# A change to a kernel

A Trainium2 kernel in raw Bass. Each change is traced through the code before it is run; then its result is given, and at the end why.

## The inputs

From the reference program:

~~~python
D_MODEL = 1024
BATCH = 1
SEQ = 256
DEPTH = 1
DEC_BATCH = 8
DEC_SEQ = 4
PAST_LEN = 256
PAGE_SIZE = 128
HEAD_DIM = 64
H_A = 8
HKV_A = 1
G_A = H_A // HKV_A
H_IDX = 8
D_IDX = 64
TOPK_A_MAX = 256
H_B = 8
HKV_B = 2
G_B = H_B // HKV_B
MOBA_BLOCK = 256
TOPK_B = 3
D_FF = 2752
ROPE_THETA = 10000.0
EPS = 1e-6
Q_BLOCK = 128
W_QA = H_A * HEAD_DIM
W_KA = HKV_A * HEAD_DIM
W_VA = HKV_A * HEAD_DIM
W_QI = H_IDX * D_IDX
W_KI = D_IDX
W_WI = H_IDX
W_QB = H_B * HEAD_DIM
W_KB = HKV_B * HEAD_DIM
W_VB = HKV_B * HEAD_DIM
N_IN = W_QA + W_KA + W_VA + W_QI + W_KI + W_WI + W_QB + W_KB + W_VB + 2 * D_MODEL
kernel_name = "hybrid_dsa_moba_macaron_step"
_drawn_inputs = setup_inputs
def setup_inputs(seed: int = 0) -> dict:
    key = jax.random.key(seed)
    ks = jax.random.split(key, 32)
    n_pages = PAST_LEN // PAGE_SIZE
    n_used = DEC_BATCH * n_pages
    n_pool = n_used + n_used // 4
    def nrm(k, shape, scale=1.0):
        return jax.random.normal(k, shape, jnp.float32) * scale
    def gain(k, shape):
        return 1.0 + 0.01 * jax.random.normal(k, shape, jnp.float32)
    page_table = jax.random.permutation(ks[7], n_pool)[:n_used].reshape(DEC_BATCH, n_pages).astype(jnp.int32)
    return {
        "x_prompt": nrm(ks[0], (BATCH, SEQ, D_MODEL)),
        "x_sample": nrm(ks[1], (DEC_BATCH, DEC_SEQ, D_MODEL)),
        "cache_k_a": nrm(ks[2], (DEPTH, n_pool, PAGE_SIZE, HKV_A, HEAD_DIM)),
        "cache_v_a": nrm(ks[3], (DEPTH, n_pool, PAGE_SIZE, HKV_A, HEAD_DIM)),
        "cache_kidx_a": nrm(ks[4], (DEPTH, n_pool, PAGE_SIZE, D_IDX)),
        "cache_k_b": nrm(ks[5], (DEPTH, n_pool, PAGE_SIZE, HKV_B, HEAD_DIM)),
        "cache_v_b": nrm(ks[6], (DEPTH, n_pool, PAGE_SIZE, HKV_B, HEAD_DIM)),
        "page_table": page_table,
        "ffn1_norm": gain(ks[8], (DEPTH, D_MODEL)),
        "ffn1_w_in": nrm(ks[9], (DEPTH, D_MODEL, 2 * D_FF), D_MODEL ** -0.5),
        "ffn1_w_out": nrm(ks[10], (DEPTH, D_FF, D_MODEL), D_FF ** -0.5),
        "mix_norm": gain(ks[11], (DEPTH, D_MODEL)),
        "w_in": nrm(ks[12], (DEPTH, D_MODEL, N_IN), D_MODEL ** -0.5),
        "q_norm_a": gain(ks[13], (DEPTH, HEAD_DIM)),
        "k_norm_a": gain(ks[14], (DEPTH, HEAD_DIM)),
        "q_norm_b": gain(ks[15], (DEPTH, HEAD_DIM)),
        "k_norm_b": gain(ks[16], (DEPTH, HEAD_DIM)),
        "gate_bias": nrm(ks[17], (DEPTH, 2 * D_MODEL), 0.01),
        "w_up_a": nrm(ks[18], (DEPTH, H_A * HEAD_DIM, D_MODEL), (H_A * HEAD_DIM) ** -0.5),
        "w_up_b": nrm(ks[19], (DEPTH, H_B * HEAD_DIM, D_MODEL), (H_B * HEAD_DIM) ** -0.5),
        "w_out": nrm(ks[20], (DEPTH, D_MODEL, D_MODEL), D_MODEL ** -0.5),
        "ffn2_norm": gain(ks[21], (DEPTH, D_MODEL)),
        "ffn2_w_in": nrm(ks[22], (DEPTH, D_MODEL, 2 * D_FF), D_MODEL ** -0.5),
        "ffn2_w_out": nrm(ks[23], (DEPTH, D_FF, D_MODEL), D_FF ** -0.5),
    }
def setup_inputs(seed=0):
    import zlib
    import numpy as np
    out = dict(_drawn_inputs(seed))
    spreads = {}
    factors = {'ffn1_norm': 7.722,
     'mix_norm': 4.898,
     'q_norm_a': 52.953,
     'k_norm_a': 32.371,
     'q_norm_b': 56.998,
     'k_norm_b': 22.032,
     'gate_bias': 64.0,
     'ffn2_norm': 42.088}
    for name, (base, spread) in spreads.items():
        noise = np.random.default_rng([zlib.crc32(name.encode()), seed]).standard_normal(out[name].shape)
        drawn = base * np.exp(spread * noise) if base else spread * noise
        out[name] = __import__('jax').numpy.asarray(drawn.astype(out[name].dtype))
    for name, factor in factors.items():
        out[name] = (out[name] * factor).astype(out[name].dtype)
    return out
~~~

## The kernel

This version passes the check below. Parts that the changes do not touch are left out, as marked.

~~~python
from contextlib import ExitStack
import numpy as np
import concourse.bass as bass
from concourse import mybir
F32 = mybir.dt.float32
F32R = mybir.dt.float32r
BF16 = mybir.dt.bfloat16
I32 = mybir.dt.int32
ALU = mybir.AluOpType
ACT = mybir.ActivationFunctionType
AX = mybir.AxisListType.X
P = 128
EPS = 1e-6
ROPE_THETA = 10000.0
NEG = -float(2.0 ** 100)
TAKEN = -3.0e38
TAKEN_LIMIT = -2.0e38
NP_TOK, N_SEQ, N_NEW = 256, 8, 4
NS_TOK = N_SEQ * N_NEW
N = NP_TOK + NS_TOK
PAST = 256
PAGE = 128
NPG = PAST // PAGE
HD = 64
HEADS = 8
TOPK_PROMPT = NP_TOK // 4
TOPK_SAMPLE = (PAST + N_NEW) // 4
NK_S = PAST + NS_TOK
D = 1024
KB = D // P
DFF = 2752
FB = -(-DFF // P)
FTAIL = DFF - (FB - 1) * P
NR, NU = 6, 4
AHEAD = NU
C_ID, C_SWAP, C_BLK, C_ONE = 0, P, 2 * P, 3 * P
C_COS, C_SIN = 4 * P, 4 * P + N
C_CAUSAL = C_SIN + N
C_MASKS = C_CAUSAL + 2 * P
C_EXP = C_MASKS + NK_S
C_EXPT = C_EXP + 2 * P
C_HSEL = C_EXPT + 2 * NS_TOK
C_ALL = C_HSEL + HEADS
def shape_constants():
    c = np.zeros((P, C_ALL), np.float32)
    half = HD // 2
    inv = (np.float32(ROPE_THETA) ** (-np.arange(half, dtype=np.float32) / np.float32(half))).astype(np.float32)
    pos = np.concatenate([np.arange(NP_TOK), np.tile(PAST + np.arange(N_NEW), N_SEQ)]).astype(np.float32)
    ang = (pos[None, :] * inv[:, None]).astype(np.float32)
    c[:, C_COS:C_COS + N] = np.tile(np.cos(ang), (4, 1))
    c[:, C_SIN:C_SIN + N] = np.tile(np.concatenate([-np.sin(ang), np.sin(ang)]), (2, 1))
# ... lines 52 to 68 left out
def weight_plan():
    units, first = [], {}
# ... lines 71 to 93 left out
    qa, ka, va = 0, wq, wq + wk
    qi = va + wk
    ki = qi + wq
    wi = ki + wk
    qb = wi + HEADS
    kb_ = qb + wq
    vb = kb_ + 2 * HD
    ga = vb + 2 * HD
    def project(*cols):
        units.append((KB, sum(w for w, _ in cols), [(0, P, 0, KB, sum(w for w, _ in cols[:i]), w, "w_in", 0, at)
                                                    for i, (w, at) in enumerate(cols)]))
    for m in range(4):
        project((P, qi + m * P))
    project((HD, ka), (HD, ka))
    project((HD, ki), (HD, ki))
    project((P, kb_))
    project((P, vb))
    project((HD, va), (HEADS, wi))
    for m in range(4):
        project((HD, qb + m * HD), (HD, qb + (m + 4) * HD))
    for m in range(4):
        project((P, qa + m * P))
    for m in range(16):
        project((P, ga + m * P))
# ... lines 118 to 125 left out
    return units, first
def packed_weights(weights):
    units, _ = weight_plan()
    out = np.zeros((len(units), P, KB, P), np.float32)
    for v, (_, _, pieces) in enumerate(units):
        for p0, np_, k0, nk, c0, w, name, r0, s0 in pieces:
            piece = weights[name][r0:r0 + nk * np_, s0:s0 + w].reshape(nk, np_, w)
            out[v, p0:p0 + np_, k0:k0 + nk, c0:c0 + w] = piece.transpose(1, 0, 2)
    return out
U_QI, U_KA, U_KI, U_KB, U_VB, U_VW, U_QB, U_QA, U_GATE, U_END = 0, 4, 5, 6, 7, 8, 9, 13, 17, 33
NORMED = [U_KA, U_KB] + list(range(U_QB, U_QA + 4))
LAST_QUERY = {U_KB: 0, U_QB + 3: 1, U_QA + 3: 2}
ROTATED = [u for u in range(U_GATE) if u not in (U_VB, U_VW)]
GAIN_OF = {U_KA: 41, U_KB: 43} | {u: 42 for u in range(U_QB, U_QB + 4)} | {u: 40 for u in range(U_QA, U_QA + 4)}
GAIN_ROWS = 44
T_VB, T_VA, T_WI, T_ALL = 0, 2 * HD, 3 * HD, 3 * HD + HEADS
X_PARTS = ((0, 2), (2, 4), (4, KB))
WARM = 16
Y_PARTS = ((0, 4), (4, 6), (6, 7), (7, KB))
IDX, MOBA, DSA = 0, 1, 2
N_STEPS = 24
STEPS_OF_SLOT = {12 + i: [2 * i, 2 * i + 1] for i in range(4)} | {17 + 2 * i: [8 + 2 * i, 9 + 2 * i] for i in range(8)}
TOK_SLOT, SCORE_SLOT = 11, 16
ROT_DELAY = 3
SEARCH_SLOT, SEARCH_STEPS = 20, 3
def step_kind(m):
    kind, a = divmod(m, 8)
    return (kind, 1, a) if a < 4 else (kind, 0, a - 4) if a < 6 else (kind, 2, a - 6)
def step_heads(form, i):
    return (i % 2, [i - i % 2, i - i % 2 + 1], 2 * P) if form == 1 else (i, [0, 1, 2, 3], P)
def out_group(m):
    kind, form, i = step_kind(m)
    g = (kind - 1) * 3 + {1: 0, 0: 1, 2: 2}[form]
    return g, i == {1: 3, 0: 1, 2: 1}[form]
def build(nc, a, o):
    units, first = weight_plan()
    ctx = ExitStack()
    with ctx:
        sems = {}
        def sem(name):
            sems[name] = ctx.enter_context(nc.semaphore(name))
            return sems[name]
        here = [-(-nc.sbuf_base // 128) * 128]
        def sb(name, shape, dt=F32, at=None):
            size = int(np.prod(shape[1:])) * (2 if dt == BF16 else 4)
            where = here[0] if at is None else at
            t = nc.alloc_sbuf_tensor_at(name, shape, dt, offset=where)
            if at is None:
                here[0] += -(-size // 32) * 32
            return t, where
        def new(name, shape, dt=F32):
            return sb(name, shape, dt)[0]
# ... lines 178 to 188 left out
        qi, _ = sb("qi", [P, 4, N], at=blk(0))
# ... lines 190 to 196 left out
        kv, _ = sb("kv", [P, 5, N], at=blk(36))
        roots, _ = sb("roots", [P, 2, N], at=blk(41))
# ... lines 199 to 202 left out
        mhi, _ = sb("mhi", [P, KB, N], F32R, at=blk(36))
        mlo, _ = sb("mlo", [P, KB, N], F32R, at=at_kt)
# ... lines 205 to 209 left out
        gains = new("gains", [P, GAIN_ROWS])
# ... lines 211 to 230 left out
        nmax = new("nmax", [P, 4 * N_STEPS])
        rsum = new("rsum", [P, 4 * N_STEPS])
        rinv = new("rinv", [P, 4 * N_STEPS])
        wi_p = new("wi_p", [P, 2, HEADS])
        wsel = new("wsel", [P, 2, HEADS])
        wcol = new("wcol", [P, 2])
        wexp = new("wexp", [P, 2, NS_TOK])
        assert here[0] <= nc.sbuf_usable_end, (here, nc.sbuf_usable_end)
        ps = [ctx.enter_context(nc.psum_tensor(f"ps{i}", [P, 512], F32)) for i in range(8)]
        zloc = ([qi[:, i, :] for i in range(4)] + [kv[:, i, :] for i in range(5)]
                + [qb[:, i, :] for i in range(4)] + [qa[:, i, :] for i in range(4)])
        KT_OF = {IDX: 0, MOBA: 1, DSA: 2}
        Q_OF = {IDX: qi, MOBA: qb, DSA: qa}
        K_OF = {IDX: kv[:, 1, :], MOBA: kv[:, 2, :], DSA: kv[:, 0, :]}
        c_ = lambda at, n, rows_=P: cst[0:rows_, at:at + n]
        raw_in = [sem(f"raw_in{i}") for i in range(NR)]
        (first_in, second_in, consts_in, gains_in, ptab_in, pages_in, out_done) = [sem(s) for s in
            "first_in second_in consts_in gains_in ptab_in pages_in out_done".split()]
        x_in = [sem(f"x_in{i}") for i in range(len(X_PARTS))]
# ... lines 250 to 252 left out
        w_hi, w_lo, unit_done = [sem(s) for s in "w_hi w_lo unit_done".split()]
        first_hi, first_lo, x_squared = [sem(s) for s in "first_hi first_lo x_squared".split()]
        (gate_scaled, silu_done, pair_free, prod_ready, h_hi, h_lo, down_evac) = [sem(s) for s in
            "gate_scaled silu_done pair_free prod_ready h_hi h_lo down_evac".split()]
        (z_ready, zsq_ready, zg_ready, zms_done, zroot_ready, zrstd_ready, zn_ready) = [sem(s) for s in
            "z_ready zsq_ready zg_ready zms_done zroot_ready zrstd_ready zn_ready".split()]
        swapped, rot_ready, rot_cos, z_final = [sem(s) for s in "swapped rot_ready rot_cos z_final".split()]
        (tok_T, tok_ready, va2_ready, wi_ready, wexp_ps, wexp_ready) = [sem(s) for s in
            "tok_T tok_ready va2_ready wi_ready wexp_ps wexp_ready".split()]
        qz_zero, qz_ready = [sem(s) for s in "qz_zero qz_ready".split()]
        (logits_done, max_done, soft_done, rinv_ready, probs_ready, probsT_done, probsT_ready) = [sem(s) for s in
            "logits_done max_done soft_done rinv_ready probs_ready probsT_done probsT_ready".split()]
        pv_done, out_hi, out_lo = [sem(s) for s in "pv_done out_hi out_lo".split()]
        idx_acc, score_ps, score_ready, sel_ready = [sem(s) for s in "idx_acc score_ps score_ready sel_ready".split()]
        (up_b_done, sig_ready, a_gated, b_gated, m_scaled, m_hi, m_lo, o_evac) = [sem(s) for s in
            "up_b_done sig_ready a_gated b_gated m_scaled m_hi m_lo o_evac".split()]
        dve_chain, pool_chain = [sem(s) for s in "dve_chain pool_chain".split()]
        LOOP_UNITS, LOOP_PAIRS = 12, 6
        G_LOOPS = FB // 2 // 3
        G_HEAD = 2
        D_LOOPS = D // P // 4
        FIRST_HALF = KB // 2
        PAGE_DMAS = 16 * 7 * N_SEQ * NPG
        MS_AFTER = (2, 1)
        SQUARES = (KB // 2, KB // 2 + 1, KB // 2 + 2)
        MS_BANK = (7, 0, 7)
        BANKS_FREE = 3
        DOWN_FREE = 3
        UP_A_BANK = (0, 1, 4, 5)
        UP_B_BANK = (7, 6, 2, 3)
        def landed(v):
            return 16 * (v // NR + 1)
        LANDED_A_TURN = 16 * (LOOP_UNITS // NR)
        def x_part(k):
            return next(i for i, (a_, b_) in enumerate(X_PARTS) if a_ <= k < b_)
        def index_among(u, those):
            return those.index(u)
        def sample_columns(ap, kind, s):
            order = "p (b s m t) -> p s m b t" if kind == MOBA else "p (b m s t) -> p s m b t"
            return ap.rearrange(order, b=N_SEQ, m=4, s=2, t=N_NEW)[:, s]
        def z_bank(u):
            return (6, 7, 1, 2)[u] if u < 4 else 6 + u % 2
        def last_of_bank(u):
            return u - 2 if u >= 6 else u - 4
        def out_views(t, bank, kind, form):
            if form < 2:
                return [(t[:, :, form * P:(form + 1) * P], bank[:, :].rearrange("p (m q) -> p m q", m=4))]
            halves = [slice(s * HD, (s + 1) * HD) for s in range(2)]
            return [(t[h, :, NP_TOK:N].rearrange("p m (b t) -> p m b t", t=N_NEW),
                     sample_columns(bank[h, 0:2 * P], kind, s)) for s, h in enumerate(halves)]
        block = ctx.enter_context(nc.Block())
        @block.sync
        def _(sp):
            def load_x(i):
                k0, k1 = X_PARTS[i]
                sp.dma_start(x[:, k0:k1, :], a["x"][:, k0:k1, :]).then_inc(x_in[i], 16)
            def load(v, it=None):
                at = 0 if it is None else LOOP_UNITS * it
                if v >= NR:
                    sp.wait_ge(w_hi, v - NR + 1 + at)
                    sp.wait_ge(w_lo, v - NR + 1 + at)
                nk = units[v][0]
                src = a["weights"][v] if it is None else a["weights"][bass.ds(v + at, 1)].rearrange("u p k c -> (u p) k c")
                if v == 0:
                    half = slice(0, FIRST_HALF)
                    sp.dma_start(raw[:, 0, half, :], src[:, half, :]).then_inc(first_in, 16)
                    load_x(0)
                    load_x(1)
                    sp.dma_start(raw[:, 1, half, :], a["weights"][1][:, half, :]).then_inc(second_in, 16)
                    half = slice(FIRST_HALF, KB)
                    sp.dma_start(raw[:, 0, half, :], src[:, half, :]).then_inc(raw_in[0], 16)
                    load_x(2)
                elif v == 1:
                    half = slice(FIRST_HALF, KB)
                    sp.dma_start(raw[:, 1, half, :], src[:, half, :]).then_inc(raw_in[1], 16)
                else:
                    sp.dma_start(raw[:, v % NR, 0:nk, :], src[:, 0:nk, :]).then_inc(raw_in[v % NR], 16)
            for f in (1, 2):
                g0, d0 = first[f"G{f}"], first[f"D{f}"]
# ... lines 332 to 335 left out
                        load(v, it)
                for v in range(g0 + G_LOOPS * LOOP_UNITS, d0):
                    load(v)
                with sp.Fori(0, D_LOOPS) as it:
                    for v in range(d0, d0 + LOOP_UNITS):
                        load(v, it)
                if f == 1:
                    for v in range(first["P"], first["G2"]):
                        load(v)
            for k0, k1 in Y_PARTS:
                sp.wait_ge(down_evac, DOWN_FREE + KB + k1)
                sp.dma_start(o["y"][:, k0:k1, :], x[:, k0:k1, :]).then_inc(out_done, 16)
            sp.wait_ge(out_done, 16 * (5 + len(Y_PARTS)))
        @block.gpsimd
        def _(pool):
            pool_ops = [0]
            def squares(r, ready, base):
                n = pool_ops[0]
                for k in range(KB + 1):
                    if k < KB:
# ... lines 356 to 358 left out
                        dst = sq_block[k % 2] if k else ssq
                        nc.gpsimd.tensor_tensor(dst, x[:, k, :], x[:, k, :], ALU.mult).then_inc(pool_chain, 1)
                    if k >= 2:
                        pool.wait_ge(pool_chain, n + 2 * k - 2)
# ... lines 363 to 365 left out
            for k in range(0, KB, 2):
                pool.wait_ge(x_squared, k + 2)
                nc.gpsimd.tensor_tensor(sq[:, k, :], sq[:, k, :], sq[:, k + 1, :], ALU.add).then_inc(squares_ready, 1)
            nc.gpsimd.dma_start(ptab[:], a["page_table"].rearrange("a b -> (a b)")[None, :]).then_inc(ptab_in, 16)
            pool.wait_ge(ptab_in, 16)
            n_pool = a["cache_v_a"].shape[0]
# ... lines 372 to 381 left out
            def sample_queries(kind):
                if kind == IDX:
                    nc.gpsimd.memset(qz[:], 0.0).then_inc(qz_zero, 1)
                    pool.wait_ge(qz_zero, 1)
                for s in range(2):
                    half = slice(s * HD, (s + 1) * HD)
                    dst = sample_columns(qz[half, kind, :], kind, s)
                    src = Q_OF[kind][half, :, NP_TOK:N].rearrange("p m (b t) -> p m b t", t=N_NEW)
                    nc.gpsimd.tensor_copy(dst, src).then_inc(qz_ready, 1)
                    pool.wait_ge(qz_ready, 2 * kind + s + 1)
            def weigh(m):
                kind, form, i = step_kind(m)
                nh, w = {1: (2, 2 * P), 0: (4, P), 2: (1, NK_S)}[form]
                pool.wait_ge(rinv_ready, m - 7)
                pool.wait_ge(soft_done, m + 1)
                pv = probs[:, m % 2, 0:nh * w].rearrange("p (h k) -> p h k", h=nh)
                r = rinv[:, 4 * m:4 * m + nh].unsqueeze(2).to_broadcast([P, nh, w])
                nc.gpsimd.tensor_tensor(pv, pv, r, ALU.mult).then_inc(probs_ready, 1)
            for u in range(U_END):
                if u - 1 != NORMED[-1]:
# ... lines 402 to 404 left out
                if u - ROT_DELAY in ROTATED:
                    i = index_among(u - ROT_DELAY, ROTATED)
                    z = zloc[u - ROT_DELAY]
                    pool.wait_ge(swapped, i + 1)
                    nc.gpsimd.tensor_tensor(z, z, c_(C_COS, N), ALU.mult).then_inc(rot_cos, 1)
                    pool.wait_ge(rot_cos, i + 1)
                    pool.wait_ge(rot_ready, i + 1)
                    nc.gpsimd.tensor_tensor(z, z, rot_tmp[:, i % 2, :], ALU.add).then_inc(z_final, 1)
                    if u - ROT_DELAY in LAST_QUERY:
                        pool.wait_ge(z_final, i + 1)
                        sample_queries(LAST_QUERY[u - ROT_DELAY])
                if u - 1 == NORMED[-1]:
                    for m in STEPS_OF_SLOT.get(u, []):
                        weigh(m)
                if u - 1 in NORMED:
                    i = index_among(u - 1, NORMED)
                    pool.wait_ge(zg_ready, i + 1)
                    pool.wait_ge(zrstd_ready, i + 1)
                    nc.gpsimd.tensor_tensor(zloc[u - 1], zloc[u - 1], roots[:, i % 2, :], ALU.mult).then_inc(zn_ready, 1)
                if u == TOK_SLOT:
                    pool.wait_ge(tok_ready, 3)
                    for s in range(2):
                        nc.gpsimd.tensor_copy(va2[:, s * HD:(s + 1) * HD], tok[0:NS_TOK, 2, T_VA:T_WI]).then_inc(va2_ready, 1)
                        pool.wait_ge(va2_ready, s + 1)
            squares(2, o_evac, 0)
        @block.scalar
        def _(act):
            act.dma_start(gains[:], a["gain_cols"]).then_inc(gains_in, 16)
            def split_hi(v, it=0):
                nk, w, _ = units[v]
                act.wait_ge(raw_in[v % NR], landed(v) + LANDED_A_TURN * it)
                if v >= NU:
                    act.wait_ge(unit_done, v - NU + 1 + LOOP_UNITS * it)
                nc.scalar.activation(whi[:, v % NU, 0:nk, 0:w], raw[:, v % NR, 0:nk, 0:w], ACT.Copy)\
                    .then_inc(w_hi, 1)
            def first_split_hi(v, half):
                act.wait_ge(raw_in[v] if half else (first_in, second_in)[v], 16)
                ks = slice(half * FIRST_HALF, (half + 1) * FIRST_HALF)
                nc.scalar.activation(whi[:, v, ks, :], raw[:, v, ks, :], ACT.Copy).then_inc(w_hi if half else first_hi, 1)
            def square(k):
                nc.scalar.activation(sq[:, k, :], x[:, k, :], ACT.Square).then_inc(x_squared, 1)
            preloads = [0]
            act.wait_ge(masks_ready, 1)
            def preload(function):
                c = 5 + preloads[0]
                preloads[0] += 1
                nc.scalar.activation(eps_col[:, c:c + 1], eps_col[:, 0:1], function)
            def root(r):
                act.wait_ge(ms_done, r + 1)
                nc.scalar.activation(rms, ps[MS_BANK[r]][:, 0:N], ACT.Sqrt, bias=eps_col[:, 0:1]).then_inc(root_ready, 1)
            def norm_hi(r, k, it=0):
                if r == 0:
                    act.wait_ge(x_in[x_part(k)], 16)
                elif r == 1:
                    act.wait_ge(down_evac, DOWN_FREE + k + 1 + 4 * it)
                else:
                    act.wait_ge(o_evac, k + 1)
                at = slice(k, k + 1) if isinstance(it, int) else bass.ds(4 * it + k, 1)
                g = slice(KB * r + k, KB * r + k + 1) if isinstance(it, int) else bass.ds(4 * it + KB * r + k, 1)
                nc.scalar.activation(nhi[:, at, :], x[:, at, :], ACT.Copy, scale=gains[:, g]).then_inc(n_hi, 1)
# ... lines 465 to 502 left out
            def gate_up(f):
                for p in range(G_HEAD):
                    pair(f, p)
                with act.Fori(0, G_LOOPS) as it:
                    for p in range(G_HEAD, G_HEAD + LOOP_PAIRS):
                        pair(f, p, it)
                for p in range(G_HEAD + G_LOOPS * LOOP_PAIRS, FB):
                    pair(f, p)
            def down_turn(it):
                v0 = first["D1"]
                for j in range(LOOP_UNITS):
                    if j % 6 >= 4:
                        norm_hi(1, 2 * (j // 6) + j % 6 - 4, it)
                    split_hi(v0 + j + AHEAD, it)
# ... lines 517 to 520 left out
            def evict(m):
                n = m - 8
                act.wait_ge(probsT_done, n + 1)
                if n >= 2:
                    act.wait_ge(pv_done, n - 1)
                if step_kind(m)[1] == 2:
                    nc.scalar.activation(probsT[:, n % 2, 0:256], ps[2 + n % 2][:, 0:256], ACT.Copy)
                    nc.scalar.activation(probsT[0:NS_TOK, n % 2, 256:384], ps[2 + n % 2][0:NS_TOK, 256:384],
                                         ACT.Copy).then_inc(probsT_ready, 1)
                else:
                    nc.scalar.activation(probsT[:, n % 2, :], ps[2 + n % 2][:, :], ACT.Copy).then_inc(probsT_ready, 1)
            def attend(m):
                kind, form, i = step_kind(m)
                nh, w = {1: (2, 2 * P), 0: (4, P), 2: (1, NK_S)}[form]
                if m >= 2:
                    k2, f2, i2 = step_kind(m - 2)
                    if k2 != IDX:
                        act.wait_ge(probsT_done, m - 2 - 8 + 1)
                    elif f2 != 2:
                        act.wait_ge(idx_acc, m - 2 + 1)
                    else:
                        act.wait_ge(score_ps, i2 + 1)
                act.wait_ge(logits_done, m + 1)
                if kind == IDX:
                    nc.scalar.activation(probs[:, m % 2, 0:nh * w], ps[m % 2][:, 0:nh * w], ACT.Relu).then_inc(soft_done, 1)
                else:
                    act.wait_ge(max_done, m - 7)
                    for h in range(nh):
                        ins = nc.scalar.activation(probs[:, m % 2, h * w:(h + 1) * w], ps[m % 2][:, h * w:(h + 1) * w],
                                                   ACT.Exp, bias=nmax[:, 4 * m + h:4 * m + h + 1],
                                                   accum_out=rsum[:, 4 * m + h:4 * m + h + 1])
                    ins.then_inc(soft_done, 1)
            def outputs_hi(m):
                if m >= 8 and out_group(m)[1]:
                    g = out_group(m)[0]
                    kind, form, _ = step_kind(m)
                    act.wait_ge(pv_done, m - 8 + 1)
                    dst_t = bhi if kind == MOBA else ahi
                    for dst, src in out_views(dst_t, ps[5 - g % 2], kind, form):
                        ins = nc.scalar.activation(dst, src, ACT.Copy)
                    ins.then_inc(out_hi, 1)
            for u in range(U_END):
# ... lines 563 to 566 left out
                for m in STEPS_OF_SLOT.get(u, []):
                    if not last_root:
                        attend(m)
                if u == TOK_SLOT:
                    for t in range(3):
                        r = P if t < 2 else NS_TOK
                        act.wait_ge(tok_T, t + 1)
                        nc.scalar.activation(tok[0:r, t, :], ps[(2, 3, 0)[t]][0:r, 0:T_ALL], ACT.Copy).then_inc(tok_ready, 1)
                    act.wait_ge(z_final, index_among(U_KB, ROTATED) + 1)
                    for name, b, w in (("k_a", 0, HD), ("kidx", 1, HD), ("k_b", 2, P), ("v_b", 3, P), ("v_a", 4, HD)):
                        act.dma_start(o[name], kv[0:w, b, :]).then_inc(out_done, 16)
                split_hi(vp + u + AHEAD)
                for m in STEPS_OF_SLOT.get(u, []):
                    outputs_hi(m - 2)
                if u == 0:
                    preload(ACT.Sqrt)
                    root(1)
                if u - 1 in NORMED:
                    i = index_among(u - 1, NORMED)
                    act.wait_ge(zms_done, i + 1)
                    if i >= 2:
                        act.wait_ge(zn_ready, i - 1)
                    nc.scalar.activation(roots[:, i % 2, :], ps[5][:, 0:N], ACT.Sqrt, bias=eps_col[:, 0:1]).then_inc(zroot_ready, 1)
                    if i == len(NORMED) - 1:
                        preload(ACT.Exp)
                if u in NORMED:
                    i = index_among(u, NORMED)
                    z = zloc[u]
                    act.wait_ge(z_ready, u + 1)
                    if i >= 2:
                        act.wait_ge(zms_done, i - 1)
                    nc.scalar.activation(act_tmp[:, i % 2, 0, :], z, ACT.Square).then_inc(zsq_ready, 1)
                    act.wait_ge(zsq_ready, i + 1)
                    nc.scalar.activation(z, z, ACT.Copy, scale=gains[:, GAIN_OF[u]:GAIN_OF[u] + 1]).then_inc(zg_ready, 1)
                if last_root:
                    for m in STEPS_OF_SLOT.get(u, []):
                        attend(m)
            evict(N_STEPS - 2)
            evict(N_STEPS - 1)
            preload(ACT.Sigmoid)
            vu = first["U"]
            def gate(j):
                for b in (j, 8 + j):
                    act.wait_ge(z_ready, U_GATE + b + 1)
                    nc.scalar.activation(gates[:, b, :], gates[:, b, :], ACT.Sigmoid,
                                         bias=gains[:, 24 + b:25 + b]).then_inc(sig_ready, 1)
            gate(0)
            outputs_hi(N_STEPS - 1)
# ... lines 615 to 618 left out
            for j in range(8):
                split_hi(vu + j + AHEAD)
                act.wait_ge(m_scaled, j + 1)
                nc.scalar.activation(mhi[:, j, :], tmp[:, j % 2, 0, :], ACT.Copy).then_inc(m_hi, 1)
                if j < 4:
                    gate(j + 4)
# ... lines 625 to 634 left out
        def _(dve):
            chained = [0]
            def link(ins):
                chained[0] += 1
                ins.then_inc(dve_chain, 1)
                dve.wait_ge(dve_chain, chained[0])
            def split_lo(v, it=0):
                nk, w, _ = units[v]
                dve.wait_ge(w_hi, v + 1 + LOOP_UNITS * it)
                nc.vector.tensor_tensor(wlo[:, v % NU, 0:nk, 0:w], raw[:, v % NR, 0:nk, 0:w],
                                        whi[:, v % NU, 0:nk, 0:w].bitcast(F32), ALU.subtract).then_inc(w_lo, 1)
            def first_split_lo(v, half):
                if half:
                    dve.wait_ge(w_hi, v + 1)
                else:
                    dve.wait_ge(first_hi, v + 1)
                ks = slice(half * FIRST_HALF, (half + 1) * FIRST_HALF)
                nc.vector.tensor_tensor(wlo[:, v, ks, :], raw[:, v, ks, :], whi[:, v, ks, :].bitcast(F32),
                                        ALU.subtract).then_inc(w_lo if half else first_lo, 1)
# ... lines 654 to 660 left out
            def norm_lo(r, k, it=0):
                dve.wait_ge(n_hi, KB * r + k + 1 + 4 * it)
                at = slice(k, k + 1) if isinstance(it, int) else bass.ds(4 * it + k, 1)
                g = slice(KB * r + k, KB * r + k + 1) if isinstance(it, int) else bass.ds(4 * it + KB * r + k, 1)
                nc.vector.scalar_tensor_tensor(nlo[:, at, :], x[:, at, :], gains[:, g], nhi[:, at, :].bitcast(F32),
                                               ALU.mult, ALU.subtract).then_inc(n_lo, 1)
            def inverse_rms(r):
                dve.wait_ge(root_ready, r + 1)
                link(nc.vector.reciprocal(rstd[:], rms))
# ... lines 670 to 715 left out
            def gate_up(f):
                for p in range(G_HEAD):
                    pair(f, p)
                with dve.Fori(0, G_LOOPS) as it:
                    for p in range(G_HEAD, G_HEAD + LOOP_PAIRS):
                        pair(f, p, it)
                for p in range(G_HEAD + G_LOOPS * LOOP_PAIRS, FB):
                    pair(f, p)
            def down_turn(f, it, q0=0):
                v0 = first[f"D{f}"] + 6 * q0
                for j in range(LOOP_UNITS):
                    q, i = divmod(j, 6)
                    if i >= 4:
                        m = i - 4
                        dve.wait_ge(unit_done, v0 + j + 1 + LOOP_UNITS * it)
                        k = 2 * (q0 + q) + m
                        xk = x[:, k:k + 1, :] if isinstance(it, int) else x[:, bass.ds(4 * it + k, 1), :]
                        bank = ps[(6, 4)[q % 2] + m]
                        nc.vector.scalar_tensor_tensor(xk, bank[:, 0:N].unsqueeze(1), 0.5, xk, ALU.mult, ALU.add)\
                            .then_inc(down_evac, 1)
                    if f == 1 and i == 5:
                        norm_lo(1, k - 1, it)
                        norm_lo(1, k, it)
                    if v0 + j + AHEAD < len(units):
                        split_lo(v0 + j + AHEAD, it)
# ... lines 741 to 749 left out
            def search_step(c):
                for work, rounds, final, mask, last_count in searches:
                    r = work.shape[0]
                    if 0 <= c < rounds:
                        link(nc.vector.max(best[0:r, :], work[:]))
                        if c == rounds - 1 and last_count:
                            link(nc.vector.memset(best[0:r, last_count:8], TAKEN))
                        link(nc.vector.match_replace(work[:], best[0:r, :], work[:], TAKEN))
                    if c == rounds:
                        link(nc.vector.tensor_scalar(work[:], work[:], TAKEN_LIMIT, NEG, ALU.is_gt, ALU.mult))
                        nc.vector.tensor_tensor(final[:], work[:], mask, ALU.add).then_inc(sel_ready, 1)
                    c -= rounds + 1
            def attend(m):
                if 8 <= m < N_STEPS:
                    kind, form, i = step_kind(m)
                    nh, w = {1: (2, 2 * P), 0: (4, P), 2: (1, NK_S)}[form]
                    dve.wait_ge(logits_done, m + 1)
                    nc.vector.tensor_reduce(nmax[:, 4 * m:4 * m + nh], ps[m % 2][:, 0:nh * w].rearrange("p (h k) -> p h k", h=nh),
                                            AX, ALU.max, negate=True).then_inc(max_done, 1)
                if m == 8:
                    dve.wait_ge(score_ps, 2)
                    nc.vector.tensor_tensor(acc_s[:], ps[3][0:NS_TOK, 0:NK_S], c_(C_MASKS, NK_S, NS_TOK), ALU.add)\
                        .then_inc(score_ready, 1)
                    dve.wait_ge(score_ready, 1)
# ... lines 774 to 794 left out
            def outputs_lo(m):
                if m >= 8 and out_group(m)[1]:
                    g = out_group(m)[0]
                    kind, form, _ = step_kind(m)
                    dve.wait_ge(out_hi, g + 1)
                    lo_t, hi_t = (blo, bhi) if kind == MOBA else (alo, ahi)
                    for (dst, src), (hi, _) in zip(out_views(lo_t, ps[5 - g % 2], kind, form),
                                                   out_views(hi_t, ps[5 - g % 2], kind, form)):
                        ins = nc.vector.tensor_tensor(dst, src, hi.bitcast(F32), ALU.subtract)
                    ins.then_inc(out_lo, 1)
            for u in range(U_END):
# ... lines 806 to 840 left out
                if u == TOK_SLOT:
# ... lines 842 to 850 left out
                    for g in range(2):
                        nc.vector.tensor_scalar(wexp[:, g, :], c_(C_EXPT + g * NS_TOK, NS_TOK), wcol[:, g:g + 1], None,
                                                ALU.mult).then_inc(wexp_ready, 1)
            vu = first["U"]
            def merged_lo(j):
                dve.wait_ge(m_hi, j + 1)
                nc.vector.tensor_tensor(mlo[:, j, :], tmp[:, j % 2, 0, :], mhi[:, j, :].bitcast(F32), ALU.subtract).then_inc(m_lo, 1)
            def gate_b(j):
                dve.wait_ge(sig_ready, 2 * j + 2)
                dve.wait_ge(up_b_done, j + 1)
                nc.vector.tensor_tensor(gates[:, 8 + j, :], gates[:, 8 + j, :], ps[UP_B_BANK[j % 4]][:, 0:N],
                                        ALU.mult).then_inc(b_gated, 1)
            gate_b(0)
            outputs_lo(N_STEPS - 1)
# ... lines 865 to 867 left out
            for j in range(8):
                dve.wait_ge(unit_done, vu + j + 1)
                nc.vector.tensor_tensor(gates[:, j, :], gates[:, j, :], ps[UP_A_BANK[j % 4]][:, 0:N],
                                        ALU.mult).then_inc(a_gated, 1)
                dve.wait_ge(a_gated, j + 1)
                dve.wait_ge(b_gated, j + 1)
                nc.vector.tensor_tensor(tmp[:, j % 2, 0, :], gates[:, j, :], gates[:, 8 + j, :], ALU.add).then_inc(m_scaled, 1)
                if j < 6:
                    split_lo(vu + j + AHEAD)
                merged_lo(j)
                if 4 <= j + 1 < 8:
                    gate_b(j + 1)
            for j in (6, 7):
                split_lo(vu + j + AHEAD)
            vo = first["O"]
            for j in range(8):
                dve.wait_ge(unit_done, vo + j + 1)
                nc.vector.tensor_tensor(x[:, j, :], ps[7 - j % 2][:, 0:N], x[:, j, :], ALU.add).then_inc(o_evac, 1)
                if j < 6:
                    split_lo(vo + j + AHEAD)
                norm_lo(2, j)
            for j in (6, 7):
                split_lo(vo + j + AHEAD)
            gate_up(2)
            for turn in range(D_LOOPS):
                down_turn(2, 0, 2 * turn)
        @block.tensor
        def _(pe):
            def unit(v, out, xs, it=0, kl=None, start=True, stop=True, x_sem=None, x_base=0, done=None):
                nk, w, _ = units[v]
                if v < 2:
                    pe.wait_ge(first_lo, v + 1)
                else:
                    pe.wait_ge(w_lo, v + 1 + LOOP_UNITS * it)
                ks = range(nk) if kl is None else kl
                for i, k in enumerate(ks):
                    if v < 2 and k == FIRST_HALF:
                        pe.wait_ge(w_lo, v + 1)
                    if x_sem:
                        pe.wait_ge(x_sem, x_base + k + 1)
                    hi, lo, r = xs(k)
                    h, l = whi[0:r, v % NU, k, 0:w], wlo[0:r, v % NU, k, 0:w]
                    nc.tensor.matmul(out[0:w, 0:N], h, hi, start=start and i == 0, stop=False)
                    nc.tensor.matmul(out[0:w, 0:N], h, lo, start=False, stop=False)
                    ins = nc.tensor.matmul(out[0:w, 0:N], l, hi, start=False, stop=stop and done is not False and i == len(ks) - 1)
                if done is not False:
                    ins.then_inc(unit_done if done is None else done, 1)
            def tail_block(v, out):
                last = units[v][0] - 1
                nc.tensor.matmul(out[:, 0:N], whi[:, v % NU, last, :], hhi[:, FB - 1, :], start=False, stop=False)
                nc.tensor.matmul(out[:, 0:N], wlo[:, v % NU, last, :], hhi[:, FB - 1, :],
                                 start=False, stop=True).then_inc(unit_done, 1)
# ... lines 920 to 923 left out
            def mean_square(r):
                if r == 0:
                    pe.wait_ge(consts_in, 16)
                pe.wait_ge(squares_ready, SQUARES[r])
                sums = [sq[:, k, :] for k in range(0, KB, 2)] if r == 0 else [ssq]
                for i, s in enumerate(sums):
                    ins = nc.tensor.matmul(ps[MS_BANK[r]][:, 0:N], c_(C_ONE, P), s, start=i == 0, stop=i == len(sums) - 1)
                ins.then_inc(ms_done, 1)
            normed = lambda k: (nhi[:, k, :], nlo[:, k, :], P)
            def two_units(v, outs, cut, x_base, between=None):
                for g in range(2):
                    unit(v + g, outs[g], normed, kl=range(cut), done=False, x_sem=n_lo, x_base=x_base)
                if between is not None:
                    mean_square(between)
                for g in range(2):
                    unit(v + g, outs[g], normed, kl=range(cut, KB), start=False, x_sem=n_lo, x_base=x_base)
# ... lines 940 to 952 left out
            def gate_up(f, r):
                for p in range(G_HEAD):
                    pair(f, p, r=r if p == 0 else None)
                with pe.Fori(0, G_LOOPS) as it:
                    for p in range(G_HEAD, G_HEAD + LOOP_PAIRS):
                        pair(f, p, it)
                v = first[f"G{f}"] + 2 * (FB - 2)
                for i, (p, g) in enumerate(((FB - 2, 0), (FB - 1, 0), (FB - 2, 1))):
                    if g == 0:
                        pe.wait_ge(pair_free, (f - 1) * FB + p + 1)
                    unit(v + i, ps[2 * (p % 3) + g], normed)
            def down_turn(f, it, q0=0):
                v = first[f"D{f}"] + 6 * q0
                for q in range(2):
                    pe.wait_ge(down_evac, KB * (f - 1) + 2 * (q0 + q) + DOWN_FREE - 2 + 4 * it)
                    for t in range(3):
                        pe.wait_ge(h_lo, (f - 1) * FB + min(FB, KB * (t + 1)))
                        for m in range(2):
                            hidden = lambda k, t=t: (hhi[:, KB * t + k, :], hlo[:, KB * t + k, :], P)
                            unit(v + 6 * q + 2 * t + m, ps[(6, 4)[q] + m], hidden, it, start=t == 0, stop=t == 2,
                                 kl=range(KB if t < 2 else FB - 1 - 2 * KB), done=None if t < 2 else False)
                            if t == 2:
                                tail_block(v + 6 * q + 2 * t + m, ps[(6, 4)[q] + m])
            gate_up(1, 0)
            with pe.Fori(0, D_LOOPS) as it:
                down_turn(1, it)
            def logits(m):
                kind, form, i = step_kind(m)
                banks = (ps[0], ps[1])
                if m:
                    pe.wait_ge(soft_done, m)
                if m == 0:
                    pe.wait_ge(tok_ready, 3)
                if i == 0 and form == 1:
                    pe.wait_ge(z_final, index_among({IDX: U_KI, MOBA: U_QB + 3, DSA: U_QA + 3}[kind], ROTATED) + 1)
                if form == 2:
                    pe.wait_ge(qz_ready, 2 * (kind + 1))
                    pe.wait_ge(pages_in, PAGE_DMAS)
                if m == 8:
                    pe.wait_ge(masks_ready, 5)
                if kind == DSA and i == 0:
                    pe.wait_ge(sel_ready, {1: 1, 0: 2, 2: 3}[form])
                k_new = K_OF[kind]
                if form == 2:
                    for g in range(2):
                        bank = banks[g]
                        if kind != IDX:
                            nc.tensor.matmul(bank[:, 0:NK_S], expb[:, g * P:(g + 1) * P],
                                             masksb[:] if kind == MOBA else sel_s[:], start=True, stop=False)
                        for b in range(4):
                            s = 4 * g + b
                            nc.tensor.matmul(bank[32 * b:32 * b + 32, 0:PAST], qz[:, kind, 32 * s:32 * s + 32],
                                             kt[:, KT_OF[kind], s, :], start=kind == IDX, stop=kind == IDX)
                        nc.tensor.matmul(bank[:, PAST:NK_S], qz[:, kind, g * P:(g + 1) * P], k_new[:, NP_TOK:N],
                                         start=kind == IDX, stop=True).then_inc(logits_done, 1)
                else:
                    _, blocks, w = step_heads(form, i)
# ... lines 1010 to 1025 left out
            def sample_scores():
                pe.wait_ge(wexp_ready, 2)
                for g in range(2):
                    pe.wait_ge(soft_done, 6 + g + 1)
                    nc.tensor.matmul(ps[3][0:NS_TOK, 0:NK_S], wexp[:, g, :], probs[:, g, 0:NK_S],
                                     start=g == 0, stop=g == 1).then_inc(score_ps, 1)
# ... lines 1032 to 1145 left out
            pe.wait_ge(out_lo, 3)
            pe.wait_ge(z_ready, U_END - 1)
            up_b(0)
            outputs(N_STEPS - 2)
            pe.wait_ge(z_ready, U_END)
            up_b(1)
            up_b(2)
# ... lines 1153 to 1157 left out
                    up_b(j)
                    pe.wait_ge(a_gated, j - 3)
                up_a(j)
            vo = first["O"]
            for j in range(8):
                if j >= 2:
                    pe.wait_ge(o_evac, j - 1)
                else:
                    pe.wait_ge(b_gated, 5 + j)
                unit(vo + j, ps[7 - j % 2], lambda k: (mhi[:, k, :], mlo[:, k, :], P), x_sem=m_lo if j == 0 else None)
            gate_up(2, 2)
            down_turn(2, 0, 0)
            down_turn(2, 0, 2)
WIDE_GAINS = "ffn1_norm mix_norm ffn2_norm gate_bias".split()
HEAD_GAINS = "q_norm_a k_norm_a q_norm_b k_norm_b".split()
LAYER_WEIGHTS = "ffn1_w_in ffn1_w_out w_in w_up_a w_up_b w_out ffn2_w_in ffn2_w_out".split()
def kernel(**inputs):
    import concourse.bacc as bacc
    from concourse.bass_utils import run_bass_kernel_spmd
# ... lines 1177 to 1181 left out
    rows = [get(n).reshape(-1, P) for n in WIDE_GAINS] + [np.tile(get(n).reshape(1, HD), (1, 2)) for n in HEAD_GAINS]
# ... lines 1183 to 1192 left out
    a = {n: nc.dram_tensor(f"in_{n}", v.shape, mybir.dt.from_np(v.dtype), kind="ExternalInput").ap()
         for n, v in laid.items()}
    o = {"y": nc.dram_tensor("out_y", (P, KB, N), F32, kind="ExternalOutput").ap()}
    for name, w in (("k_a", HD), ("v_a", HD), ("kidx", HD), ("k_b", P), ("v_b", P)):
        o[name] = nc.dram_tensor(f"out_{name}", (w, N), F32, kind="ExternalOutput").ap()
# ... lines 1198 to 1206 left out
~~~

## The check

Each version is built for the chip and then run in the instruction-level simulator with its race detector on. The run must end, and the outputs must be finite and agree with the reference within bounds. A version can fail by a data race, a semaphore race, a deadlock, NaN or inf, wrong values, a read of memory that it has not written, or a refusal by the build. The simulator fills memory that was never written with NaN and refuses most reads of bytes that still belong to an earlier tile.

## Change 1, to the kernel above

~~~diff
--- before.py
+++ after.py
@@ -104,8 +104,7 @@
                                                     for i, (w, at) in enumerate(cols)]))
     for m in range(4):
         project((P, qi + m * P))
-    project((HD, ka), (HD, ka))
-    project((HD, ki), (HD, ki))
+    project((HD, ka), (HD, ki))
     project((P, kb_))
     project((P, vb))
     project((HD, va), (HEADS, wi))
@@ -132,11 +131,11 @@
             piece = weights[name][r0:r0 + nk * np_, s0:s0 + w].reshape(nk, np_, w)
             out[v, p0:p0 + np_, k0:k0 + nk, c0:c0 + w] = piece.transpose(1, 0, 2)
     return out
-U_QI, U_KA, U_KI, U_KB, U_VB, U_VW, U_QB, U_QA, U_GATE, U_END = 0, 4, 5, 6, 7, 8, 9, 13, 17, 33
-NORMED = [U_KA, U_KB] + list(range(U_QB, U_QA + 4))
+U_QI, U_KAI, U_KB, U_VB, U_VW, U_QB, U_QA, U_GATE, U_END = 0, 4, 5, 6, 7, 8, 12, 16, 32
+NORMED = [U_KAI, U_KB] + list(range(U_QB, U_QA + 4))
 LAST_QUERY = {U_KB: 0, U_QB + 3: 1, U_QA + 3: 2}
 ROTATED = [u for u in range(U_GATE) if u not in (U_VB, U_VW)]
-GAIN_OF = {U_KA: 41, U_KB: 43} | {u: 42 for u in range(U_QB, U_QB + 4)} | {u: 40 for u in range(U_QA, U_QA + 4)}
+GAIN_OF = {U_KAI: 41, U_KB: 43} | {u: 42 for u in range(U_QB, U_QB + 4)} | {u: 40 for u in range(U_QA, U_QA + 4)}
 GAIN_ROWS = 44
 T_VB, T_VA, T_WI, T_ALL = 0, 2 * HD, 3 * HD, 3 * HD + HEADS
 X_PARTS = ((0, 2), (2, 4), (4, KB))
@@ -144,10 +143,10 @@
 Y_PARTS = ((0, 4), (4, 6), (6, 7), (7, KB))
 IDX, MOBA, DSA = 0, 1, 2
 N_STEPS = 24
-STEPS_OF_SLOT = {12 + i: [2 * i, 2 * i + 1] for i in range(4)} | {17 + 2 * i: [8 + 2 * i, 9 + 2 * i] for i in range(8)}
-TOK_SLOT, SCORE_SLOT = 11, 16
+STEPS_OF_SLOT = {11 + i: [2 * i, 2 * i + 1] for i in range(4)} | {16 + 2 * i: [8 + 2 * i, 9 + 2 * i] for i in range(8)}
+TOK_SLOT, SCORE_SLOT = 10, 15
 ROT_DELAY = 3
-SEARCH_SLOT, SEARCH_STEPS = 20, 3
+SEARCH_SLOT, SEARCH_STEPS = 19, 3
 def step_kind(m):
     kind, a = divmod(m, 8)
     return (kind, 1, a) if a < 4 else (kind, 0, a - 4) if a < 6 else (kind, 2, a - 6)
@@ -237,7 +236,7 @@
         wexp = new("wexp", [P, 2, NS_TOK])
         assert here[0] <= nc.sbuf_usable_end, (here, nc.sbuf_usable_end)
         ps = [ctx.enter_context(nc.psum_tensor(f"ps{i}", [P, 512], F32)) for i in range(8)]
-        zloc = ([qi[:, i, :] for i in range(4)] + [kv[:, i, :] for i in range(5)]
+        zloc = ([qi[:, i, :] for i in range(4)] + [kv[:, i, :] for i in (0, 2, 3, 4)]
                 + [qb[:, i, :] for i in range(4)] + [qa[:, i, :] for i in range(4)])
         KT_OF = {IDX: 0, MOBA: 1, DSA: 2}
         Q_OF = {IDX: qi, MOBA: qb, DSA: qa}
@@ -259,6 +258,7 @@
         swapped, rot_ready, rot_cos, z_final = [sem(s) for s in "swapped rot_ready rot_cos z_final".split()]
         (tok_T, tok_ready, va2_ready, wi_ready, wexp_ps, wexp_ready) = [sem(s) for s in
             "tok_T tok_ready va2_ready wi_ready wexp_ps wexp_ready".split()]
+        keys_apart, keys_twice = sem("keys_apart"), sem("keys_twice")
         qz_zero, qz_ready = [sem(s) for s in "qz_zero qz_ready".split()]
         (logits_done, max_done, soft_done, rinv_ready, probs_ready, probsT_done, probsT_ready) = [sem(s) for s in
             "logits_done max_done soft_done rinv_ready probs_ready probsT_done probsT_ready".split()]
@@ -268,6 +268,7 @@
             "up_b_done sig_ready a_gated b_gated m_scaled m_hi m_lo o_evac".split()]
         dve_chain, pool_chain = [sem(s) for s in "dve_chain pool_chain".split()]
         LOOP_UNITS, LOOP_PAIRS = 12, 6
+        KEYS_AFTER = 18
         G_LOOPS = FB // 2 // 3
         G_HEAD = 2
         D_LOOPS = D // P // 4
@@ -279,7 +280,7 @@
         BANKS_FREE = 3
         DOWN_FREE = 3
         UP_A_BANK = (0, 1, 4, 5)
-        UP_B_BANK = (7, 6, 2, 3)
+        UP_B_BANK = (6, 7, 2, 3)
         def landed(v):
             return 16 * (v // NR + 1)
         LANDED_A_TURN = 16 * (LOOP_UNITS // NR)
@@ -342,6 +343,13 @@
                 if f == 1:
                     for v in range(first["P"], first["G2"]):
                         load(v)
+                        if v - first["P"] == KEYS_AFTER:
+                            sp.wait_ge(z_final, index_among(U_KAI, ROTATED) + 1)
+                            for half in range(2):
+                                sp.dma_start(kv[half * HD:(half + 1) * HD, 1, :], kv[HD:P, 0, :]).then_inc(keys_apart, 16)
+                        if v - first["P"] == KEYS_AFTER + 1:
+                            sp.wait_ge(keys_apart, 32)
+                            sp.dma_start(kv[HD:P, 0, :], kv[0:HD, 0, :]).then_inc(keys_twice, 16)
             for k0, k1 in Y_PARTS:
                 sp.wait_ge(down_evac, DOWN_FREE + KB + k1)
                 sp.dma_start(o["y"][:, k0:k1, :], x[:, k0:k1, :]).then_inc(out_done, 16)
@@ -420,7 +428,8 @@
                     i = index_among(u - 1, NORMED)
                     pool.wait_ge(zg_ready, i + 1)
                     pool.wait_ge(zrstd_ready, i + 1)
-                    nc.gpsimd.tensor_tensor(zloc[u - 1], zloc[u - 1], roots[:, i % 2, :], ALU.mult).then_inc(zn_ready, 1)
+                    r = HD if u - 1 == U_KAI else P
+                    nc.gpsimd.tensor_tensor(zloc[u - 1][0:r], zloc[u - 1][0:r], roots[0:r, i % 2, :], ALU.mult).then_inc(zn_ready, 1)
                 if u == TOK_SLOT:
                     pool.wait_ge(tok_ready, 3)
                     for s in range(2):
@@ -573,6 +582,7 @@
                         act.wait_ge(tok_T, t + 1)
                         nc.scalar.activation(tok[0:r, t, :], ps[(2, 3, 0)[t]][0:r, 0:T_ALL], ACT.Copy).then_inc(tok_ready, 1)
                     act.wait_ge(z_final, index_among(U_KB, ROTATED) + 1)
+                    act.wait_ge(keys_apart, 32)
                     for name, b, w in (("k_a", 0, HD), ("kidx", 1, HD), ("k_b", 2, P), ("v_b", 3, P), ("v_a", 4, HD)):
                         act.dma_start(o[name], kv[0:w, b, :]).then_inc(out_done, 16)
                 split_hi(vp + u + AHEAD)
@@ -597,7 +607,8 @@
                         act.wait_ge(zms_done, i - 1)
                     nc.scalar.activation(act_tmp[:, i % 2, 0, :], z, ACT.Square).then_inc(zsq_ready, 1)
                     act.wait_ge(zsq_ready, i + 1)
-                    nc.scalar.activation(z, z, ACT.Copy, scale=gains[:, GAIN_OF[u]:GAIN_OF[u] + 1]).then_inc(zg_ready, 1)
+                    r = HD if u == U_KAI else P
+                    nc.scalar.activation(z[0:r], z[0:r], ACT.Copy, scale=gains[0:r, GAIN_OF[u]:GAIN_OF[u] + 1]).then_inc(zg_ready, 1)
                 if last_root:
                     for m in STEPS_OF_SLOT.get(u, []):
                         attend(m)
@@ -882,7 +893,7 @@
             vo = first["O"]
             for j in range(8):
                 dve.wait_ge(unit_done, vo + j + 1)
-                nc.vector.tensor_tensor(x[:, j, :], ps[7 - j % 2][:, 0:N], x[:, j, :], ALU.add).then_inc(o_evac, 1)
+                nc.vector.tensor_tensor(x[:, j, :], ps[6 + j % 2][:, 0:N], x[:, j, :], ALU.add).then_inc(o_evac, 1)
                 if j < 6:
                     split_lo(vo + j + AHEAD)
                 norm_lo(2, j)
@@ -984,7 +995,7 @@
                 if m == 0:
                     pe.wait_ge(tok_ready, 3)
                 if i == 0 and form == 1:
-                    pe.wait_ge(z_final, index_among({IDX: U_KI, MOBA: U_QB + 3, DSA: U_QA + 3}[kind], ROTATED) + 1)
+                    pe.wait_ge(z_final, index_among({IDX: U_KAI, MOBA: U_QB + 3, DSA: U_QA + 3}[kind], ROTATED) + 1)
                 if form == 2:
                     pe.wait_ge(qz_ready, 2 * (kind + 1))
                     pe.wait_ge(pages_in, PAGE_DMAS)
@@ -992,6 +1003,10 @@
                     pe.wait_ge(masks_ready, 5)
                 if kind == DSA and i == 0:
                     pe.wait_ge(sel_ready, {1: 1, 0: 2, 2: 3}[form])
+                if m == 0:
+                    pe.wait_ge(keys_apart, 32)
+                if m == 16:
+                    pe.wait_ge(keys_twice, 16)
                 k_new = K_OF[kind]
                 if form == 2:
                     for g in range(2):
@@ -1164,7 +1179,7 @@
                     pe.wait_ge(o_evac, j - 1)
                 else:
                     pe.wait_ge(b_gated, 5 + j)
-                unit(vo + j, ps[7 - j % 2], lambda k: (mhi[:, k, :], mlo[:, k, :], P), x_sem=m_lo if j == 0 else None)
+                unit(vo + j, ps[6 + j % 2], lambda k: (mhi[:, k, :], mlo[:, k, :], P), x_sem=m_lo if j == 0 else None)
             gate_up(2, 2)
             down_turn(2, 0, 0)
             down_turn(2, 0, 2)
~~~

### Trace

1. The hunks in order.
- `weight_plan`: one unit with columns (ka, ki) replaces the units (ka, ka) and (ki, ki). The plan loses one unit.
- Unit names: U_KAI=4, U_KB=5, U_VB=6, U_VW=7, U_QB=8, U_QA=12, U_GATE=16, U_END=32. NORMED and GAIN_OF follow.
- STEPS_OF_SLOT, TOK_SLOT, SCORE_SLOT and SEARCH_SLOT each move down by one.
- `zloc`: kv blocks (0, 2, 3, 4) for units 4 to 7.
- New semaphores keys_apart and keys_twice; KEYS_AFTER=18; UP_B_BANK becomes (6, 7, 2, 3).
- Sync queue: two DMAs kv[HD:P,0] to both halves of kv block 1, then one DMA kv[0:HD,0] to kv[HD:P,0].
- GpSimd and ScalarE: gain and rstd multiply only rows 0:64 for U_KAI. ScalarE waits keys_apart before the output DMAs.
- DVE and PE: the O units use ps[6 + j%2]. PE `logits`: U_KAI, plus waits at m=0 and m=16.

2. Columns and rows. The piece builder gives ka c0=0, w=64 and ki c0=64, w=64, so the unit width is 128. `zloc[4]` is kv block 0, with ka in rows 0-63 and ki in rows 64-127. `zloc` has 4+4+4+4 = 16 entries, matching U_GATE=16. V_B lands in block 3 and va/wi in block 4, the places the output DMAs name.

3. Does normalising half a unit spoil ki? ScalarE squares the whole z into act_tmp, waits zsq_ready, then scales z[0:64] by gains[0:64, 41:42]. GpSimd multiplies z[0:64] by roots[0:64]. Rows 64-127 keep the evacuated projection, as the old unnormed ki did. For ka the mean square must be per 64 rows; the filling of C_BLK is left out, but unit U_KB already holds two heads under the same norm, so the matrix must separate the halves. All new operands start at partition 0 and match in shape. The upper rows of `roots` are still written, only unused.

4. Rotation. ROTATED is now [0..5, 8..15], 14 entries, with U_KAI at index 4 and U_KB at 5. The sine table is tiled twice over 64-row heads, and the cosine four times over 32 rows, so both halves rotate independently. GpSimd does unit 4 at u=7: it waits swapped 5, multiplies, waits rot_cos 5 and rot_ready 5, adds, and increments z_final to 5. The increments are made in unit order and each belongs to a GpSimd instruction's completion.

5. The first copies. After load P+18, Sync does `sp.wait_ge(z_final, 5)` and issues two DMAs, each 64x288 fp32, both reading kv[64:128,0] and writing kv[0:64,1] and kv[64:128,1]. They share keys_apart. The Trainium skill's DMA page warns that an intermediate count of a shared semaphore tells nothing; every wait here is for 32, the whole of both increments, and no third DMA adds to it. That meets the rule.

6. Could block 1 still be in use as FFN memory? kv sits over region blk(36), and no engine now evacuates into block 1, so the DMA is its first writer after the FFN. z_final 5 follows swapped 5, a PE completion after unit P+4. The tensor page states that matmuls start and complete in program order, so all earlier down matmuls are finished. No printed earlier reader survives that wait.

7. Is there a circular wait? Load v waits w_hi and w_lo at v-5, so v=P+18 needs unit P+12 split. ScalarE splits P+12 at slot u=8 (`split_hi(vp + u + AHEAD)`), which needs unit_done through P+8. The new ScalarE wait comes at u=10, before splitting P+14. Thus P+18 can be loaded with nothing from slot 10. The keys_twice copy follows load P+19, needing P+13, split at u=9. Also before slot 10. z_final 5 comes from GpSimd u=7. DVE's matching low split is left out in part, but its printed body waits only on w_hi. Sync then goes on to P+20 once keys_apart is 32. No cycle appears.

8. PE at m=0 waits tok_ready 3, z_final 5 and keys_apart 32. z_final 5 also covers the four qi units. The needed loads and splits lie below slot 10, while m=0 belongs to slot 11; even placed a slot early it follows unit 8. So block 1 is complete in both halves before the first IDX read, and the sample IDX steps 6 and 7 come later on the same queue.

9. The second copy. `sp.wait_ge(keys_apart, 32)` precedes overwriting kv[64:128,0], so both reads of ki have landed first. Its source kv[0:64,0] was final at z_final 5. The concurrent `k_a` output DMA reads rows 0:64 only: read against read. The `kidx` DMA reads kv[0:64,1] after ScalarE's keys_apart wait. DSA reads K_OF = kv[:,0] first at m=16, where keys_twice 16 is waited; m=17 to 23 follow on that queue.

10. Could `mhi`, also at blk(36), overwrite block 0 while the second copy runs? PE saw keys_twice before m=16, and ScalarE's later steps wait logits_done 17, long before mhi is written. Whether lines 615 to 618 guard the output DMAs is left out; the change adds no such reader.

11. PSUM parity. z_bank gives unit 30 bank 6 and unit 31 bank 7. PE waits z_ready 31, units 0 to 30 evacuated, then up_b(0) into bank 6: free. After z_ready 32, up_b(1) goes into bank 7: free. DVE's gate_b reads `UP_B_BANK[j % 4]`, the same table.

12. O units. j=0 writes bank 6 after b_gated 5, i.e. gate_b(4), which read UP_B_BANK[0]=6. j=1 writes bank 7 after b_gated 6, gate_b(5), bank 7. A middle trip, j=4, waits o_evac 3, so unit j=2 has left bank 6. DVE reads the same ps[6 + j%2]. The last, j=7, now sits in bank 7, which is MS_BANK[2]. Is it overwritten early by mean_square(2)? PE waits squares_ready 6, the result of summing all eight x blocks; x[:,7] exists only with o_evac 8, the evacuation of that bank. Lines 356-358 and 363-365 are left out, but a complete sum forces the order.

13. Weight slots after the removed unit. raw uses v%6, whi v%4, and landed(v) = 16*(v//6+1), all in absolute v. Loop turns add 12 units, a multiple of both, and 32 to raw_in. Shifting later units by one keeps these consistent. Weights are packed from the same plan.

14. Slots. STEPS: 11..14 for m=0..7, then 16, 18, ..., 30 for m=8..23; U_END-1 = 31 remains after the last, as before. The special slot after NORMED[-1]=15 is 16. MOBA waits U_QB+3=11, index 9, z_final 10, from u=14, ahead of slot 16. U_KAI and U_KB are now adjacent normed units; i%2 buffers are guarded by zms_done i-1 and zn_ready i-1, as for the consecutive QB units.

15. One thing cannot be closed: the bank of the swap matmul is in left-out lines, and index parity against slots flipped after unit 5. If that bank alternated it could meet tok_T's bank 3, but no printed line shows it.

16. Weighing. No fault was found in the printed lines. The riskiest new access is the overwrite of kv[64:128,0], closed by `sp.wait_ge(keys_apart, 32)` before it and `pe.wait_ge(keys_twice, 16)` after it. What remains is a bank conflict in unseen lines. The forecast is a pass.

Verdict before the run: it passes the check (chance of passing: 83 in 100).

### Result

The version passed the check. It also gave the right result on a Trainium2 chip.

## Why change 1 passed

A near version failed with a data race:

~~~text
PsumBankConflict: PSUM bank conflict (core 0): PE WRITE(ps7) and the earlier DVE READ(ps7) both use PSUM bank 7, partitions 0-31, and nothing orders them: the earlier instruction is DVE instruction #431 and engine PE is only synchronized with DVE instructions through #429.
Prior Instruction I-3258 : DVE TensorTensor wait:S[up_b_done]>=6 out=[dt.float32@gates_66_set+3744:[[4608, 128], [1, 288]]] in=[dt.float32@gates_66_set+3744:[[4608, 128], [1, 288]], dt.float32@ps7_set:[[512, 128], [1, 288]]] op=AluOpType.mult  update:S[b_gated]++1
[cut]
~~~

From that version to this one:

~~~diff
--- before.py
+++ after.py
@@ -894,5 +894,5 @@
             for j in range(8):
                 dve.wait_ge(unit_done, vo + j + 1)
-                nc.vector.tensor_tensor(x[:, j, :], ps[7 - j % 2][:, 0:N], x[:, j, :], ALU.add).then_inc(o_evac, 1)
+                nc.vector.tensor_tensor(x[:, j, :], ps[6 + j % 2][:, 0:N], x[:, j, :], ALU.add).then_inc(o_evac, 1)
                 if j < 6:
                     split_lo(vo + j + AHEAD)
@@ -1180,5 +1180,5 @@
                 else:
                     pe.wait_ge(b_gated, 5 + j)
-                unit(vo + j, ps[7 - j % 2], lambda k: (mhi[:, k, :], mlo[:, k, :], P), x_sem=m_lo if j == 0 else None)
+                unit(vo + j, ps[6 + j % 2], lambda k: (mhi[:, k, :], mlo[:, k, :], P), x_sem=m_lo if j == 0 else None)
             gate_up(2, 2)
             down_turn(2, 0, 0)
~~~

Removing one unit turns the bank parity at the end of the projections. With `z_bank` giving `6 + u % 2`, the last two units, 30 and 31, use banks 6 and 7. `up_b(0)` starts after `z_ready` 31, so `UP_B_BANK` now begins (6, 7).

The O units must follow that order. `pe.wait_ge(b_gated, 5 + j)` makes O unit 0 wait for `gate_b(4)`, which reads bank 6, and O unit 1 for `gate_b(5)`, which reads bank 7. `ps[6 + j % 2]` matches this on PE, and DVE reads the same bank.

The near version kept `ps[7 - j % 2]`: O unit 0 wrote ps7 with `b_gated` waited for only through `gate_b(4)`. The message names the pair: PE's write of ps7 and the DVE multiply I-3258, waiting `up_b_done` 6 at gates offset 3744 = 13 x 288, so `gate_b(5)`. PE was ordered through DVE #429, and the read is #431.

In the starting kernel `UP_B_BANK` began (7, 6), so `7 - j % 2` matched. The deciding rule is the skill page's: two engines must not use one PSUM bank and quadrant unordered; the message enforces it and the code supplies the pairing.

The trace in hindsight. The forecast was right. Step 12 decided it: it paired O units 0 and 1 with `gate_b(4)` and `gate_b(5)` by bank, the pairing that the near version breaks. Step 16 ranked the keys overwrite as riskiest; the run places the break at the O banks.

Step 15 is false in "index parity against slots flipped after unit 5": index minus unit in ROTATED is 0 through U_KB and -2 from U_QB on, in both versions. The pass settles its doubt about the swap bank for the simulator, and the chip run gave the right result.

Among the steps resting on left-out lines: 3 (the filling of C_BLK), 6 (who increments `swapped`, what else lies at blk(36)), 7 (where DVE splits these units), 10 (guards on the output DMAs), 11 (the body of `up_b`) and 12 (the waits inside `squares`).

To carry over. When a change removes a unit from a sequence that alternates PSUM banks by index, recompute the bank of each later stage and match every semaphore count that frees a bank to the access that last used that bank.
